# A change to a kernel

A Trainium2 kernel in Tile. Each change is traced through the code before it is run; then its result is given, and at the end why.

## The reference

~~~python
import numpy as np
def setup_inputs():
    batch, seq, dim = 32, 512, 1024
    return {
        "x": np.random.randn(batch, seq, dim).astype(np.float32),
        "divisor": float(dim),
    }
def reference(x: np.ndarray, divisor: float) -> np.ndarray:
    return (np.sum(x, axis=-1) / divisor).astype(np.float32)
import numpy as _np_drawn
_drawn = setup_inputs
def setup_inputs():
    _np_drawn.random.seed(247205658)
    return _drawn()
~~~

## The kernel

This version passes the check below.

~~~python
import copy
import dataclasses
from contextlib import ExitStack
import concourse.bass as bass
import concourse.tile as tile
from concourse import bass_utils, mybir
from concourse._compat import with_exitstack
F32 = mybir.dt.float32
ADD = mybir.AluOpType.add
COPY = mybir.ActivationFunctionType.Copy
AX = mybir.AxisListType.X
SP = mybir.EngineType.SP
DVE = mybir.EngineType.DVE
POOL = mybir.EngineType.Pool
def start_loads_at_once(nc):
    first, body = nc.main_func.blocks[0], nc.main_func.blocks[1]
    loads = []
    for i in body.instructions:
        if i.engine == SP:
            if type(i).__name__ != "InstDMACopy" or (i.sync_info and i.sync_info.on_wait):
                break
            loads.append(i)
    names = {i.name for i in loads}
    assert names
    body.instructions = [i for i in body.instructions if i.name not in names]
    at = next(
        k for k, i in enumerate(first.instructions) if i.engine == SP and type(i).__name__ == "InstDrain"
    )
    first.instructions = first.instructions[:at] + loads + first.instructions[at:]
def with_sync(i, on_wait=None, on_update=None):
    s = i.sync_info or mybir.SyncInfo(on_wait=(), on_update=())
    return copy.replace(
        i,
        sync_info=mybir.SyncInfo(
            on_wait=s.on_wait if on_wait is None else on_wait,
            on_update=s.on_update if on_update is None else on_update,
        ),
    )
def latest_wait_first(nc):
    def rank(i, w):
        own = {"DVE": "DVE_", "Activation": "Activation_", "SP": "DVE_", "Pool": "DVE_"}
        if w.ant_name.startswith("DMAHW") and i.engine != SP:
            return 0
        return 1 if w.ant_name.startswith(own.get(str(i.engine).split(".")[-1], "?")) else 2
    for block in nc.main_func.blocks[1:2]:
        block.instructions = [
            with_sync(i, on_wait=tuple(sorted(i.sync_info.on_wait, key=lambda w: rank(i, w))))
            if i.sync_info and len(i.sync_info.on_wait) > 1
            else i
            for i in block.instructions
        ]
def close_while_storing(nc, landed):
    body, end = nc.main_func.blocks[1], nc.main_func.blocks[-1]
    own = dict(sync_type="semaphore", id=landed.num, ant_name=landed.name)
    def update(mode, value):
        return (mybir.SyncUpdate(update_mode=mode, update_value=value, **own),)
    store = [i for i in body.instructions if i.engine == SP and type(i).__name__ == "InstDMACopy"][-1]
    (lane,) = store.sync_info.on_update
    (done,) = [w for w in store.sync_info.on_wait if w.ant_name.startswith("DVE_")]
    result = [i for i in body.instructions if i.engine == DVE and i.sync_info and i.sync_info.on_update][-1]
    (count,) = result.sync_info.on_update
    assert (count.id, count.update_mode, count.update_value) == (done.id, "sem-inc", 1)
    drain, *rest = end.instructions
    assert drain.engine == SP and type(drain).__name__ == "InstDrain"
    needs = {w.id: w for w in drain.sync_info.on_wait}
    assert needs[lane.id].wait_value > lane.update_value
    needs[lane.id] = dataclasses.replace(
        needs[lane.id], wait_value=needs[lane.id].wait_value - lane.update_value
    )
    assert needs[done.id].wait_value == done.wait_value
    needs[done.id] = dataclasses.replace(done, wait_value=done.wait_value - 1)
    last = nc.sync.wait_ge(landed, 17).ins
    assert nc.main_func.blocks[-1].instructions[-1].name == last.name
    (clear,) = [i for i in rest if getattr(i, "op_name", "") == "EVENT_SEMAPHORE_RANGE_CLEAR"]
    body.instructions = [
        with_sync(i, on_update=update("sem-inc", 1)) if i.name == result.name else i
        for i in body.instructions
        if i.name != store.name
    ]
    issued = dataclasses.replace(done, id=landed.num, ant_name=landed.name, wait_value=1)
    stores = {
        u.id
        for i in body.instructions
        if i.engine == SP and type(i).__name__ == "InstDMACopy" and "out_" in str(i.outs[0])
        for u in i.sync_info.on_update
    }
    before = [w for w in needs.values() if w.id not in stores]
    after = [w for w in needs.values() if w.id in stores]
    waits = [nc.sync.wait_ge(landed, 1).ins for _ in range(len(before) + len(after))]
    waits = [with_sync(i, on_wait=(w,), on_update=()) for i, w in zip(waits, before + after)]
    end.instructions = [
        *waits[: len(before)],
        with_sync(store, on_wait=(issued,), on_update=update("sem-add-imm", 16)),
        *waits[len(before) :],
        copy.replace(clear, engine=SP),
        with_sync(last, on_update=update("sem-sub-imm", 17)),
    ]
@with_exitstack
def kernel_body(
    ctx: ExitStack,
    tc: tile.TileContext,
    x: bass.AP,
    divisor: float,
    out: bass.AP,
):
    nc = tc.nc
    landed = nc.alloc_semaphore("landed")
    nc.at_finalize(start_loads_at_once)
    nc.at_finalize(latest_wait_first)
    nc.at_finalize(lambda nc: close_while_storing(nc, landed))
    xf = x.flatten_outer_dims()
    N, D = xf.shape
    P = nc.NUM_PARTITIONS
    scale = 1.0 / float(divisor)
    J = N // P
    assert J * P == N
    F, L = 15, 16
    M = J - F - L
    W = M + L
    x_first = bass.AP(tensor=x.tensor, offset=0, ap=[[F * D, P], [D, F], [1, D]])
    x_main = bass.AP(tensor=x.tensor, offset=P * F * D, ap=[[W * D, P], [D, M], [1, D]])
    x_last = bass.AP(tensor=x.tensor, offset=P * F * D + M * D, ap=[[W * D, P], [D, L], [1, D]])
    o_first = bass.AP(tensor=out.tensor, offset=0, ap=[[F, P], [1, F]])
    o_main = bass.AP(tensor=out.tensor, offset=P * F, ap=[[W, P], [1, M]])
    o_last = bass.AP(tensor=out.tensor, offset=P * F + M, ap=[[W, P], [1, L]])
    first = [(2, 0), (13, 0)]
    main = [(14, 0)] * 5 + [(14, 4), (13, 5)]
    last = [(9, 4), (4, 2), (2, 1)]
    assert sum(n for n, _ in first) == F
    assert sum(n for n, _ in main) == M and sum(n for n, _ in last) == L - 1
    pad = ctx.enter_context(tc.tile_pool(name="pad", bufs=1))
    pad.tile([P, 224], F32, name="pad")
    bulk = ctx.enter_context(tc.tile_pool(name="bulk", bufs=3))
    one = ctx.enter_context(tc.tile_pool(name="one", bufs=1))
    psum = ctx.enter_context(tc.tile_pool(name="junk", bufs=4, space=bass.MemoryType.PSUM))
    c = 512
    t4 = one.tile([P, 4, D], F32, name="t4")
    t2 = one.tile([P, 2, D], F32, name="t2")
    pa = one.tile([P, 768], F32, name="pa")[:, :c]
    pb = one.tile([P, D - c + 16], F32, name="pb")[:, : D - c + 2]
    res0 = one.tile([P, F], F32, name="res0")
    res = one.tile([P, M], F32, name="res")
    fin = one.tile([P, L], F32, name="fin")
    nc.gpsimd.memset(pb[:, D - c :], 0.0)
    def load(dst, src):
        tc.keep_in_program_order(nc.sync.dma_start(out=dst, in_=src))
    def act_sum(dst, src, by=1.0):
        junk = psum.tile([P, D], F32, name="junk")
        nc.scalar.activation(junk, src, COPY, scale=by, accum_out=dst)
    def dve_mean(dst, src, by=scale):
        h = src.shape[-1] // 2
        nc.vector.tensor_tensor_reduce(
            out=src[:, :h], in0=src[:, :h], in1=src[:, h:], scale=by, scalar=0.0,
            op0=ADD, op1=ADD, accum_out=dst,
        )
    for loads, src, dst in ((first, x_first, res0), (main, x_main, res)):
        j = 0
        for rows, on_act in loads:
            t = bulk.tile([P, 14, D], F32, name="t")
            load(t[:, :rows, :], src[:, j : j + rows, :])
            d = rows - on_act
            for i in range(d, rows):
                act_sum(dst[:, j + i : j + i + 1], t[:, i, :])
            nc.vector.reduce_sum(out=dst[:, j : j + d], in_=t[:, :d, :], axis=AX)
            j += rows
        nc.gpsimd.tensor_scalar_mul(out=dst, in0=dst, scalar1=scale)
    j = 0
    for rows, on_act in last:
        t = bulk.tile([P, 14, D], F32, name="t")[:, :rows, :] if rows > 4 else t4 if rows == 4 else t2
        load(t, x_last[:, j : j + rows, :])
        d = rows - on_act
        for i in range(rows):
            if i < d:
                dve_mean(fin[:, j + i : j + i + 1], t[:, i, :])
            else:
                act_sum(fin[:, j + i : j + i + 1], t[:, i, :], by=scale)
        j += rows
    load(pa, x_last[:, j, :c])
    load(pb[:, : D - c], x_last[:, j, c:])
    tc.keep_in_program_order(nc.sync.dma_start(out=o_first, in_=res0))
    tc.keep_in_program_order(nc.sync.dma_start(out=o_main, in_=res))
    dve_mean(pb[:, D - c : D - c + 1], pa, by=1.0)
    dve_mean(fin[:, j:], pb)
    tc.keep_in_program_order(nc.sync.dma_start(out=o_last, in_=fin))
_INS = ['x', 'divisor']
_OUTS = [((32, 512), 'float32')]
_NUMBERS = {'divisor': 1024.0}
def kernel(**inputs):
    import numpy as _np
    import concourse.bacc as _bacc
    import concourse.tile as _tile
    from concourse import mybir as _mybir
    from concourse.bass_utils import run_bass_kernel_spmd as _run
    nc = _bacc.Bacc("TRN2", target_bir_lowering=False, num_devices=1)
    arrays, args = {}, []
    for name in _INS:
        if name in _NUMBERS:
            args.append(_NUMBERS[name])
            continue
        a = _np.ascontiguousarray(inputs[name])
        if a.dtype.kind in "iu":
            a = a.astype(_np.int64)
        arrays[f"in_{name}_dram"] = a
        args.append(nc.dram_tensor(f"in_{name}_dram", a.shape, _mybir.dt.from_np(a.dtype), kind="ExternalInput").ap())
    for i, (shape, dtype) in enumerate(_OUTS):
        dt = _mybir.dt.from_np(_np.dtype(dtype))
        args.append(nc.dram_tensor(f"out_{i}_dram", shape, dt, kind="ExternalOutput").ap())
    with _tile.TileContext(nc) as tc:
        kernel_body(tc, *args)
    r = _run(nc, [arrays], core_ids=[0])
    got = tuple(r.results[0][f"out_{i}_dram"] for i in range(len(_OUTS)))
    return got[0]
~~~

## The check

Each version is built for the chip and then run in the instruction-level simulator with its race detector on. The run must end, and the outputs must be finite and agree with the reference within bounds. A version can fail by a data race, a semaphore race, a deadlock, NaN or inf, wrong values, a read of memory that it has not written, or a refusal by the build. The simulator fills memory that was never written with NaN and refuses most reads of bytes that still belong to an earlier tile. Tile gives a tile its slot at its first write; tiles of one tag take their slots in the order in which the code first writes them, while other ready work may be reordered; a deadlock over slots is found when the kernel is built. The race detector takes semaphore waits and drains, with what follows from them, as order. Queue order serves between TensorE's matmuls and transposes, except in the row-tile case below; on another engine it does not order a compute instruction's write after an earlier compute instruction's read, whatever the distance. It also counts as data races, when nothing orders them, two engines on one PSUM bank and 32-partition quadrant, reads included; two matmuls from different row tiles of one tiling mode into one bank and quadrant; and two Pool instructions in which different Q7 cores both read or both write the same 16 partitions, the cores being counted from each operand's start partition. A wait on an engine's compute instruction covers its earlier compute instructions. Most reads of SBUF or PSUM bytes last written under another tensor's name are refused, padding included.

## Change 1, to the kernel above

~~~diff
--- before.py
+++ after.py
@@ -12,6 +12,7 @@
 SP = mybir.EngineType.SP
 DVE = mybir.EngineType.DVE
 POOL = mybir.EngineType.Pool
+ACT = mybir.EngineType.Activation
 def start_loads_at_once(nc):
     first, body = nc.main_func.blocks[0], nc.main_func.blocks[1]
     loads = []
@@ -54,7 +55,7 @@
     own = dict(sync_type="semaphore", id=landed.num, ant_name=landed.name)
     def update(mode, value):
         return (mybir.SyncUpdate(update_mode=mode, update_value=value, **own),)
-    store = [i for i in body.instructions if i.engine == SP and type(i).__name__ == "InstDMACopy"][-1]
+    (store,) = [i for i in body.instructions if i.engine == ACT and type(i).__name__ == "InstDMACopy"]
     (lane,) = store.sync_info.on_update
     (done,) = [w for w in store.sync_info.on_wait if w.ant_name.startswith("DVE_")]
     result = [i for i in body.instructions if i.engine == DVE and i.sync_info and i.sync_info.on_update][-1]
@@ -69,7 +70,7 @@
     )
     assert needs[done.id].wait_value == done.wait_value
     needs[done.id] = dataclasses.replace(done, wait_value=done.wait_value - 1)
-    last = nc.sync.wait_ge(landed, 17).ins
+    last = nc.sync.wait_ge(landed, 18).ins
     assert nc.main_func.blocks[-1].instructions[-1].name == last.name
     (clear,) = [i for i in rest if getattr(i, "op_name", "") == "EVENT_SEMAPHORE_RANGE_CLEAR"]
     body.instructions = [
@@ -77,7 +78,7 @@
         for i in body.instructions
         if i.name != store.name
     ]
-    issued = dataclasses.replace(done, id=landed.num, ant_name=landed.name, wait_value=1)
+    issued = dataclasses.replace(done, id=landed.num, ant_name=landed.name, wait_value=2)
     stores = {
         u.id
         for i in body.instructions
@@ -86,14 +87,19 @@
     }
     before = [w for w in needs.values() if w.id not in stores]
     after = [w for w in needs.values() if w.id in stores]
+    others = tuple(w for w in store.sync_info.on_wait if w.id != done.id)
+    own_done = with_sync(nc.scalar.wait_ge(landed, 1).ins, on_wait=others, on_update=update("sem-inc", 1))
+    issued_too = nc.sync.wait_ge(landed, 2).ins
     waits = [nc.sync.wait_ge(landed, 1).ins for _ in range(len(before) + len(after))]
     waits = [with_sync(i, on_wait=(w,), on_update=()) for i, w in zip(waits, before + after)]
     end.instructions = [
         *waits[: len(before)],
+        own_done,
         with_sync(store, on_wait=(issued,), on_update=update("sem-add-imm", 16)),
+        issued_too,
         *waits[len(before) :],
         copy.replace(clear, engine=SP),
-        with_sync(last, on_update=update("sem-sub-imm", 17)),
+        with_sync(last, on_update=update("sem-sub-imm", 18)),
     ]
 @with_exitstack
 def kernel_body(
@@ -181,7 +187,7 @@
     tc.keep_in_program_order(nc.sync.dma_start(out=o_main, in_=res))
     dve_mean(pb[:, D - c : D - c + 1], pa, by=1.0)
     dve_mean(fin[:, j:], pb)
-    tc.keep_in_program_order(nc.sync.dma_start(out=o_last, in_=fin))
+    tc.keep_in_program_order(nc.scalar.dma_start(out=o_last, in_=fin))
 _INS = ['x', 'divisor']
 _OUTS = [((32, 512), 'float32')]
 _NUMBERS = {'divisor': 1024.0}
~~~

### Trace

**1. The diff, hunk by hunk.**
- Hunk 1 adds `ACT = mybir.EngineType.Activation`.
- Hunk 2 picks `store` as the only ACT `InstDMACopy` in the body.
- Hunk 3 raises `last` from `landed >= 17` to `>= 18`.
- Hunk 4 raises the store's wait on `landed` from 1 to 2.
- Hunk 5 adds `own_done` (ACT: waits `others`, `landed` +1) and `issued_too` (SP: `landed >= 2`), puts both in the end block, and makes the final subtraction 18.
- Hunk 6 issues the `o_last` DMA from `nc.scalar`.
- No tile, tag, shape or PSUM bank changes.

**2. Hunk 2: does the unpacking find exactly one store?** All loads go through `load`, which uses `nc.sync`; `o_first` and `o_main` are `nc.sync` too. The only `nc.scalar.dma_start` is `o_last`. `(store,) = [...]` gets one element. `start_loads_at_once` looks only at `i.engine == SP` and stops at the first SP instruction with a wait, which comes long before the stores, so it never touches this one.

**3. The asserts after it.** The DMAs number 2 + 7 + 3 + 2 loads and 3 stores, so 17. Over 8 hardware-DMA lanes taken in turn, the seventeenth falls on a lane already used twice: `needs[lane.id].wait_value` would be 48 against `lane.update_value` 16, and 48 > 16 holds. Could moving the issuer change the lane? The lane allocator is not printed. The eight lanes are described as one set for hardware DMAs, not one set per issuer, so the seventeenth position should stand. The assert would fail only if ACT's DMA received an unused lane, which is a small build risk.

`(done,)` needs one DVE wait. `fin` is last written by `dve_mean(fin[:, j:], pb)`, and ACT has not waited for that instruction before, so one wait on a name beginning `DVE_` is expected. `result` is the same final DVE instruction. `needs[done.id].wait_value == done.wait_value` compares two waits for that last DVE tick.

**4. Who writes `fin` before the store reads it?** Columns by row: the load of 9 gives `d = 5`, so DVE writes 0..4 and ACT 5..8. The load of 4 gives `d = 2`: DVE 9, 10; ACT 11, 12. The load of 2 gives `d = 1`: DVE 13; ACT 14. Column 15 is the final DVE operation with `j = 15`. All 16 columns are written.

The DVE part: `result` gets `on_update=update("sem-inc", 1)` on `landed`; an update attached to an engine instruction fires at its completion, and earlier DVE instructions are covered by it.

The ACT part: formerly the SP waits in `before` stood ahead of the store. Now the store sits on ACT and those SP waits do not hold ACT back. Is anything left to cover ACT's accumulator writes? `others = tuple(w for w in store.sync_info.on_wait if w.id != done.id)` takes every non-DVE wait of the original store. A DMA issue is sequencer work, and the Trainium skill's PSUM page says that the sequencer waits only for dispatch of prior engine instructions, not completion. A store reading ACT-written columns therefore requires a semaphore wait, and automatic dependency tracking with separate engine and sequencer clocks supplies it. It lands in `others`, and `own_done` waits for it before the store in ACT's stream. The generated wait list itself is not printed, and this step rests on that tracking.

**5. Can `own_done` hang?** Its placeholder wait `landed >= 1` is replaced by `on_wait=others`. Those waits concern ACT's earlier instructions and possibly an earlier DMA on the same lane or a previous output store. All of those were issued in the body by SP or ACT, before the end block. None depends on `landed`. The increment therefore arrives and no cycle forms. If `others` has two entries, one instruction carries two waits; `latest_wait_first` shows body instructions with several waits at this same stage, so that form exists.

**6. `landed`, value by value.** Start 0. DVE's `result` adds 1; ACT's `own_done` adds 1; these two come in either order. The store's wait is `wait_value=2`, and its DMA adds 16 only after that. Can `>= 2` be met without both? Before the DMA is issued the only increments are these two, each of 1, so 2 requires both. `issued_too` on SP also waits for 2; it may observe 2 or up to 18, but any value of 2 or more has both beneath it. The last wait, `>= 18`, needs 1 + 1 + 16, which is the full total. A DMA's partial count, say 17, does not satisfy it, in agreement with the skill's DMA page that only the complete increment means landed data. No smaller subset meets any of the three waits.

**7. The range clear.** `copy.replace(clear, engine=SP)` runs after `issued_too`. ACT's `own_done` reads the Activation semaphore and perhaps a DMA lane; could the clear strike first? `own_done` increments `landed` only after its waits pass, and SP goes past `issued_too` only with that increment, so the clear follows. The last two DVE instructions' waits on the `pa` and `pb` loads are ordered likewise through the final one's `landed` increment. Without `issued_too` this clear would be unordered against ACT's wait; the line closes it. The store no longer increments its old lane, and `needs[lane.id]` is reduced by 16, so SP does not wait for a missing increment. The DVE value is also reduced by one, matching the update replaced on `result`.

**8. The subtraction.** `update("sem-sub-imm", 18)` happens after `landed >= 18`. ACT's wait at 2 precedes the DMA, which precedes 18; SP's `issued_too` is earlier on the same queue. The remainder is 0, with no wait outstanding.

**9. The instructions' places.** The body drops the store by name, and `end.instructions` is rebuilt. SP sees before-waits, `issued_too`, after-waits, clear, last; ACT sees `own_done`, store. The temporary instructions appended by `nc.scalar.wait_ge` and `nc.sync.wait_ge` are not duplicated, since the list is replaced. `stores` still collects the lanes of `o_first` and `o_main`, both SP, and these are awaited before the clear.

**10. Legality of hunk 6.** The DMA is fp32 SBUF to DRAM without cast, legal as a hardware-generated DMA from ACT. `keep_in_program_order` now receives an instruction of another engine; its body is not shown. An extra order from `o_main` to `o_last` would agree with the code, and `fin`'s dependency places the store after ACT's sums anyway.

**11. Weighing.** The riskiest new access is the store's read of ACT's columns of `fin`, closed by `own_done` carrying `others`. The riskiest semaphore action is the SP clear, closed by `issued_too`. What remains is the detector's treatment of two unordered increments behind one wait, which are both always required, and builder asserts about the lane. The forecast is a pass.

Verdict before the run: it passes the check (chance of passing: 73 in 100).

### Result

The version passed the check.

## Why change 1 passed

A near version failed with a data race:

~~~text
RaceCondition: Single-core race (core 0)
READ(fin_74) without proper synchronization with prior op WRITE(fin_74) which is Activation instruction #13, but this READ is only synchronized with Activation instructions through #12. The current op is SDMA packets on HWDGE queue of Activation (qActDynamicHW) engines 0,1,2,3,4,5,6,7,8,9,10,11,12,13,14,15 (#0 on engine 0).
Prior Instruction I-137 : ACT Activation wait:S[Activation_49]>=9 out=[dt.float32@junk_136_set:[[1024, 128], [1, 1024]], dt.float32@fin_74_set+8:[[16, 128], [1, 1]]] in=[dt.float32@t_123_set+8192:[[14336, 128], [1, 1024]], 0, 0.0009765625, 0] func=ActivationFunctionType.Copy  update:S[Activation_49]++1
[cut]
~~~

From that version to this one:

~~~diff
--- before.py
+++ after.py
@@ -71,5 +71,5 @@
     assert needs[done.id].wait_value == done.wait_value
     needs[done.id] = dataclasses.replace(done, wait_value=done.wait_value - 1)
-    last = nc.sync.wait_ge(landed, 17).ins
+    last = nc.sync.wait_ge(landed, 18).ins
     assert nc.main_func.blocks[-1].instructions[-1].name == last.name
     (clear,) = [i for i in rest if getattr(i, "op_name", "") == "EVENT_SEMAPHORE_RANGE_CLEAR"]
@@ -79,5 +79,5 @@
         if i.name != store.name
     ]
-    issued = dataclasses.replace(done, id=landed.num, ant_name=landed.name, wait_value=1)
+    issued = dataclasses.replace(done, id=landed.num, ant_name=landed.name, wait_value=2)
     stores = {
         u.id
@@ -88,14 +88,17 @@
     before = [w for w in needs.values() if w.id not in stores]
     after = [w for w in needs.values() if w.id in stores]
-    issued_too = nc.sync.wait_ge(landed, 1).ins
+    others = tuple(w for w in store.sync_info.on_wait if w.id != done.id)
+    own_done = with_sync(nc.scalar.wait_ge(landed, 1).ins, on_wait=others, on_update=update("sem-inc", 1))
+    issued_too = nc.sync.wait_ge(landed, 2).ins
     waits = [nc.sync.wait_ge(landed, 1).ins for _ in range(len(before) + len(after))]
     waits = [with_sync(i, on_wait=(w,), on_update=()) for i, w in zip(waits, before + after)]
     end.instructions = [
         *waits[: len(before)],
+        own_done,
         with_sync(store, on_wait=(issued,), on_update=update("sem-add-imm", 16)),
         issued_too,
         *waits[len(before) :],
         copy.replace(clear, engine=SP),
-        with_sync(last, on_update=update("sem-sub-imm", 17)),
+        with_sync(last, on_update=update("sem-sub-imm", 18)),
     ]
 @with_exitstack
~~~

The store could most easily have broken on `with_sync(store, on_wait=(issued,), ...)`, which discards the waits that Tile gave it. In the unchanged kernel the store followed `*waits[: len(before)]` on SP; on ACT those no longer precede it.

In this version `own_done` carries `others`, the store's waits other than `done`, and adds 1 to `landed`. `issued` needs 2, so both DVE's result and ACT's sums must have completed first.

The near version's `issued` waited for 1, which only DVE's result supplies. Its message names the pair: Activation #13 writing `fin_74_set+8`, read by the ACT queue's DMA, synchronized only through #12.

The numbers fit. ACT makes 9 sums in `main` and 7 in `last`. The thirteenth writes column 8 and waits `S[Activation_49]>=9`, as a pool of four `junk` slots gives; the sixteenth would likewise wait for 12. Likely columns 11, 12 and 14 were exposed too; the printed message names only column 8.

The rule comes from the message, and the Trainium skill's PSUM page agrees: the sequencer waits for earlier instructions to be dispatched, not completed.

On a chip. No chip run of this version is shown, and a pass in the simulator leaves that open.

The trace in hindsight. Step 4 decided it: it named ACT's columns 5..8, 11, 12 and 14, saw that the SP waits no longer hold ACT back, and closed the risk with `others`. The count in step 3, 14 loads and 3 stores, is right. Step 3 guessed at the unprinted lane allocator, step 4 at the generated wait list, and step 10 at `keep_in_program_order`. The pass settles that the asserts hold and that `others` covers ACT's writes. It also settles, in the simulator, step 11's doubt about two unordered increments behind one wait.

To carry over. When a hand-edited DMA moves to the queue of an engine that wrote part of its source, check that the rewritten waits still cover that engine's own completion, since the old queue's waits no longer guard it.
